# A change to a kernel

A Trainium2 kernel in Tile for eight cores. Each change is traced through the code before it is run; then its result is given, and at the end why.

## The inputs

From the reference program:

~~~python
D_MODEL = 1024
BATCH = 1
SEQ = 512
DEPTH = 1
HG_HEADS = 8
HG_DK = 128
HG_DV = D_MODEL // HG_HEADS
HG_KW = HG_HEADS * HG_DK
HG_VW = HG_HEADS * HG_DV
CHUNK = 64
CV_WIDTH = D_MODEL
CV_GROUPS = 8
CONV_K = 3
PROJ_WIDTHS = (HG_KW, HG_KW, HG_VW, HG_VW, CV_WIDTH, CV_WIDTH, CV_WIDTH, D_MODEL, D_MODEL)
PROJ_W = sum(PROJ_WIDTHS)
SPLIT_IDX = tuple(int(v) for v in np.cumsum(PROJ_WIDTHS)[:-1])
N_KEYS = 128
N_EXPERTS = N_KEYS * N_KEYS
PK_HEADS = 8
PK_DKEY = 256
PK_HALF = PK_DKEY // 2
PK_TOPK = 16
PEER_BLOCK = 128
PLE_DIM = 256
LN_EPS = 1e-5
RMS_EPS = 1e-6
ALPHA = (2.0 * DEPTH) ** 0.25
BETA = (8.0 * DEPTH) ** -0.25
kernel_name = "hybrid_hgrn2_shortconv_peer_deepnorm"
_drawn_inputs = setup_float32
def setup_float32(seed: int = 0) -> dict:
    key = jax.random.key(0)
    ks = jax.random.split(key, 20)
    f32 = jnp.float32
    nrm = lambda k, shape, s: jax.random.normal(k, shape, f32) * s
    return {
        "x": nrm(ks[0], (BATCH, SEQ, D_MODEL), 1.0),
        "p": nrm(ks[1], (DEPTH, BATCH, SEQ, PLE_DIM), 1.0),
        "w_in": nrm(ks[2], (DEPTH, D_MODEL, PROJ_W), D_MODEL ** -0.5),
        "lb_param": nrm(ks[3], (DEPTH + 1, HG_KW), 0.5),
        "hg_norm_g": 1.0 + nrm(ks[4], (DEPTH, HG_VW), 0.02),
        "conv_w": nrm(ks[5], (DEPTH, CONV_K, CV_WIDTH), CONV_K ** -0.5),
        "conv_b": nrm(ks[6], (DEPTH, CV_WIDTH), 0.02),
        "w_branch_a": nrm(ks[7], (DEPTH, HG_VW, D_MODEL), BETA * HG_VW ** -0.5),
        "w_branch_b": nrm(ks[8], (DEPTH, CV_WIDTH, D_MODEL), BETA * CV_WIDTH ** -0.5),
        "w_out": nrm(ks[9], (DEPTH, D_MODEL, D_MODEL), BETA * D_MODEL ** -0.5),
        "ln1_g": 1.0 + nrm(ks[10], (DEPTH, D_MODEL), 0.02),
        "ln1_b": nrm(ks[11], (DEPTH, D_MODEL), 0.02),
        "pk_w_q": nrm(ks[12], (DEPTH, D_MODEL, PK_HEADS * PK_DKEY), D_MODEL ** -0.5),
        "pk_sub_keys": nrm(ks[13], (DEPTH, PK_HEADS, 2, N_KEYS, PK_HALF), PK_HALF ** -0.5),
        "pk_u": nrm(ks[14], (DEPTH, N_EXPERTS, D_MODEL), D_MODEL ** -0.5),
        "pk_v": nrm(ks[15], (DEPTH, N_EXPERTS, D_MODEL), BETA),
        "ln2_g": 1.0 + nrm(ks[16], (DEPTH, D_MODEL), 0.02),
        "ln2_b": nrm(ks[17], (DEPTH, D_MODEL), 0.02),
        "ple_w_gate": nrm(ks[18], (DEPTH, D_MODEL, D_MODEL), D_MODEL ** -0.5),
        "ple_w_proj": nrm(ks[19], (DEPTH, PLE_DIM, D_MODEL), PLE_DIM ** -0.5),
    }
def setup_float32(seed=0):
    import zlib
    import numpy as np
    out = dict(_drawn_inputs(seed))
    spreads = {}
    factors = {'hg_norm_g': 5.348, 'conv_b': 4.018, 'ln2_g': 3.176, 'ln2_b': 3.194}
    for name, (base, spread) in spreads.items():
        noise = np.random.default_rng([zlib.crc32(name.encode()), seed]).standard_normal(out[name].shape)
        drawn = base * np.exp(spread * noise) if base else spread * noise
        out[name] = __import__('jax').numpy.asarray(drawn.astype(out[name].dtype))
    for name, factor in factors.items():
        out[name] = (out[name] * factor).astype(out[name].dtype)
    return out
def setup_inputs():
    return {k: jnp.asarray(v).astype(jnp.bfloat16) for k, v in setup_float32(0).items()}
~~~

## The kernel

This version passes the check below. Parts that the changes do not touch are left out, as marked.

~~~python
import numpy as np
import concourse.bass as bass
from concourse import mybir
from concourse.kernels.custom_comms import mesh
BF = mybir.dt.bfloat16
F32 = mybir.dt.float32
I32 = mybir.dt.int32
F16 = mybir.dt.float16
F32R = mybir.dt.float32r
A = mybir.AluOpType
AF = mybir.ActivationFunctionType
AX = mybir.AxisListType.X
ET = mybir.EngineType
ALPHA = 2.0 ** 0.25
LN_EPS = 1e-5
RMS_EPS = 1e-6
ALL = ("core_a", "core_b", "hbm")
GROUPS = [list(range(8))]
SYNC = mybir.DependencyInfo(mybir.DependencyClass.Sync, mybir.DependencyReason.DATA)
def input_shard_spec():
    return {
        "p": (None, None, ALL, None),
# ... lines 23 to 33 left out
def kernel(tc, ins, outs):
    with tc.manual_schedule(engines={ET.PE, ET.DVE, ET.Activation, ET.Pool, ET.SP}):
        _body(tc, ins, outs)
def _body(tc, ins, outs):
    nc = tc.nc
    V, S, G, T, SY = nc.vector, nc.scalar, nc.gpsimd, nc.tensor, nc.sync
    out = outs[0]
    with (
        tc.tile_pool(name="sb", bufs=1) as sb,
        tc.tile_pool(name="db", bufs=2) as db,
        tc.tile_pool(name="dr", bufs=1, space=bass.MemoryType.DRAM) as dr,
        tc.tile_pool(name="pp", bufs=1, space=bass.MemoryType.PSUM) as pp,
    ):
        def ps(tag, shape=(128, 512), dt=F32):
            return pp.tile(list(shape), dt, name=f"ps{tag}", tag=f"p{tag}")
        def gate(dma, inst):
            tc.add_manual_dep(dma.ins, inst.ins.name, SYNC, reason="hold a bulk load back")
        def f5(name, dt=F32, w=512, keep=False):
            if keep:
                return sb.tile([128, w], dt, name=name)
            return sb.tile([128, w], dt, name=name, tag="b" if dt in (BF, F16) else "f", bufs=3 if dt in (BF, F16) else 8)
        xs = sb.tile([128, 4, 1024], BF, name="xs", tag="xs")
        xr = ins["x"][0].rearrange("(m p) d -> p m d", p=128)
        vec = sb.tile([8, 128], BF, name="vec")
        vec1 = sb.tile([32, 128], BF, name="vec1")
        wrm = sb.tile([128, 512], BF, name="wrm")
        V.memset(wrm[:], 0.0)
        def warm(n, tag):
            pw = ps(tag)
            for _ in range(n):
                T.matmul(pw[:], lhsT=wrm[:, 0:128], rhs=wrm[:], start=True, stop=True)
        warm(6, 7)
        def load_x(lo, hi):
            SY.dma_start(out=xs[:, :, lo:hi], in_=xr[:, :, lo:hi])
        load_x(0, 256)
        load_x(256, 512)
        S.dma_start(out=vec[0:2, :], in_=ins["lb_param"][:, :])
        S.dma_start(out=vec[2:3, :], in_=ins["hg_norm_g"][:, :])
        S.dma_start(out=vec[3:6, :], in_=ins["conv_w"][0])
        S.dma_start(out=vec[6:7, :], in_=ins["conv_b"][:, :])
        pid = SY.partition_id()
        wi = sb.tile([128, 8, 1152], BF, name="wi", tag="wi")
        wir = ins["w_in"][0].rearrange("(k p) c -> p k c", p=128)
        GQ, GF, GV, GO, GCB, GCC, GCH, GGA, GGB = range(9)
        def load_wi(g, ks):
            SY.dma_start(out=wi[:, ks, g * 128:(g + 1) * 128], in_=wir[:, ks, bass.ds(pid * 128 + g * 1024, 128)])
# ... lines 80 to 87 left out
        w8 = sb.tile([128, 4, 8, 128], BF, name="w8", tag="w8")
        wa, wb = w8[:, 0], w8[:, 1]
        SY.dma_start(out=wb, in_=ins["w_branch_b"][0].rearrange("(p k) c -> p k c", p=128))
        SY.dma_start(out=wa, in_=ins["w_branch_a"][0].rearrange("(p k) c -> p k c", p=128))
        u = sb.tile([128, 16, 1024], BF, name="u", tag="uv")
        ur = ins["pk_u"][0].rearrange("(a p) d -> p a d", p=128)
        def load_u(a):
            return SY.dma_start(out=u[:, a * 2:(a + 1) * 2, :], in_=ur[:, a * 2:(a + 1) * 2, :])
        def load_ua(a):
            return SY.dma_start(out=u[:, a, :], in_=ur[:, a, :])
        wo = sb.tile([128, 8, 1024], BF, name="wo", tag="wo")
        wor = ins["w_out"][0].rearrange("(k p) c -> p k c", p=128)
        def load_wo(k):
            return SY.dma_start(out=wo[:, k, :], in_=wor[:, k, :])
# ... lines 102 to 105 left out
        ident = sb.tile([128, 128], BF, name="ident")
        G.memset(ident[:], 1.0)
        G.affine_select(ident[:], ident[:], [[1, 128]], A.is_equal, 0.0, base=0, channel_multiplier=-1)
        ident = ident[:]
        identf = sb.tile([128, 128], F32, name="identf")
        V.memset(identf[:], 1.0 / 1024)
        G.affine_select(identf[:], identf[:], [[1, 128]], A.is_equal, 0.0, base=0, channel_multiplier=-1)
        ones128 = sb.tile([128, 128], BF, name="ones128")
        V.memset(ones128[:], 1.0 / 128)
        scanm = sb.tile([128, 8, 64], BF, name="scanm")
        V.memset(scanm[:], 1.0)
        V.memset(scanm[:, :, 0:1], 0.0)
        mask01 = sb.tile([128, 128], BF, name="mask01")
        V.memset(mask01[:], 1.0)
        eps_r = sb.tile([128, 1], F32, name="eps_r")
        V.memset(eps_r[:], RMS_EPS)
        eps_l = sb.tile([128, 1], F32, name="eps_l")
        V.memset(eps_l[:], LN_EPS)
        onef = sb.tile([128, 1], F32, name="onef")
        V.memset(onef[:], 1.0)
        cu = sb.tile([128, 514], F32, name="cu", tag="cu")
# ... lines 127 to 130 left out
        ident16 = sb.tile([128, 128], F16, name="ident16")
        G.tensor_copy(ident16[:], ident)
        pairm = sb.tile([128, 2, 64], F32, name="pairm")
# ... lines 134 to 136 left out
        sel = sb.tile([128, 8, 16], BF, name="sel")
# ... lines 138 to 141 left out
        ident2 = sb.tile([128, 64], F16, name="ident2")
        G.tensor_scalar(ident2[:], pairm[:, 0:64], 1024.0, None, op0=A.mult)
        ones16 = sb.tile([128, 128], F16, name="ones16")
        G.memset(ones16[:], 1.0)
        eps8 = sb.tile([128, 1], F32, name="eps8")
        G.memset(eps8[:], 8 * LN_EPS)
        onesk = sb.tile([128, 128], F32, name="onesk")
        G.memset(onesk[:], 1.0 / 1024)
        xT = sb.tile([128, 8, 512], BF, name="xT", tag="xT")
        def xt(k):
            pt = ps((0, 1, 2, 3, 6, 7, 0, 1)[k], (128, 4, 128), BF)
            for m in range(4):
                T.transpose(pt[:, m, :], xs[:, m, k * 128:(k + 1) * 128], ident)
            if k % 2 == 0:
                V.tensor_copy(xT[:, k, :], pt[:].rearrange("p m t -> p (m t)"))
            else:
                S.activation(xT[:, k, :], pt[:].rearrange("p m t -> p (m t)"), AF.Copy)
        def zmm(z, g, ks):
            for k in ks:
                i = T.matmul(z[:], lhsT=wi[:, k, g * 128:(g + 1) * 128], rhs=xT[:, k, :], start=(k == 0), stop=(k == 7))
            return i
# ... lines 163 to 171 left out
        cv = sb.tile([128, 8], F32, name="cv")
        V.tensor_copy(cv[:, 0:2], pv[:, 0:2])
        V.tensor_scalar(cv[:, 2:7], pv[:, 2:7], 0.5, None, op0=A.mult)
        c12 = sb.tile([128, 2], F32, name="c12")
        V.tensor_tensor(c12[:, 0:1], cv[:, 0:1], cv[:, 1:2], op=A.subtract)
        S.activation(c12[:, 1:2], c12[:, 0:1], AF.Tanh, scale=0.5)
        c1 = sb.tile([128, 1], F32, name="c1")
        c2 = sb.tile([128, 1], F32, name="c2")
        c2n = sb.tile([128, 1], F32, name="c2n")
# ... lines 181 to 194 left out
        eb = f5("eb", keep=True)
# ... lines 196 to 215 left out
        vv = sb.tile([128, 4, 128], F16, name="vv", tag="s_vv")
# ... lines 217 to 226 left out
        ket = sb.tile([128, 4, 128], F16, name="ket", tag="s_ket")
# ... lines 228 to 239 left out
        st = sb.tile([128, 2, 128], F32, name="st")
        sbf = sb.tile([128, 7, 128], F16, name="sbf")
        at = sb.tile([128, 4, 128], F16, name="at", tag="s_at")
# ... lines 243 to 263 left out
        for c_ in cv2:
            S.activation(sgo[:, c_], sgo[:, c_], AF.Ln, bias=onef[:])
        for c_ in cv2:
            S.activation(sgo[:, c_], sgo[:, c_], AF.Exp, scale=-1.0)
        V.scalar_tensor_tensor(y1[:], cu[:, 1:513], cv[:, 4:5], y1[:], op0=A.mult, op1=A.add)
        yall = sb.tile([128, 8, 512], BF, name="yall", tag="yall")
        oall = sb.tile([128, 8, 512], F16, name="oall", tag="xs")
        mT = sb.tile([128, 8, 64], BF, name="mT")
# ... lines 272 to 283 left out
        cc3.remote_dma_broadcast_einops(yall[:], yc[:], remote_sem=cc3.sems[0], repeat="R (j k) f -> S (R j) k f", sizes={"k": 8})
        cc3.wait_inc(cc3.sems[0], 16, acquire=[yall[:]])
        zga = ps(4)
        zmm(zga, GGA, range(4))
# ... lines 288 to 290 left out
        for c_ in cv2:
# ... lines 292 to 296 left out
        for c_ in cv2:
            S.activation(lms[:, c_], pms[:, c_], AF.Ln, bias=eps_r[:])
        for c_ in cv2:
# ... lines 300 to 305 left out
        for j, c_ in enumerate(cv2):
            cc3.remote_dma_broadcast_einops(oall[:, :, c_], of[:, c_], remote_sem=cc3.sems[1 + j], repeat="R (j k) f -> S (R j) k f", sizes={"k": 8})
            cc3.wait_inc(cc3.sems[1 + j], 16, acquire=[oall[:, :, c_]])
        S.preload_act_table_set("exp_and_others")
        sga = f5("sga", keep=True)
# ... lines 311 to 319 left out
        xo = sb.tile([128, 512], BF, name="xo", tag="s_at")
# ... lines 321 to 323 left out
        uT = sb.tile([128, 8, 2048], BF, name="uT", tag="uT")
        ucount = [0]
        banks = [6, 7]
        def fill_t(bank):
# ... lines 328 to 330 left out
            for k in range(8):
                T.transpose(pt[:, k, :], u[:, a, k * 128:(k + 1) * 128], ident)
            def evac(eng):
                es = slice(a * 128, (a + 1) * 128)
                if eng == "S":
                    S.activation(uT[:, :, es], pt[:], AF.Copy)
                else:
                    V.tensor_copy(uT[:, :, es], pt[:])
            return evac
        def fill(n, eng="V"):
            for _ in range(n):
                if ucount[0] < 16:
                    fill_t(banks[ucount[0] % len(banks)])(eng)
        pvb = ps(1, (128, 32), BF)
        T.transpose(pvb[:], vec1[:], ident[0:32, 0:32])
        cv1 = sb.tile([128, 32], F32, name="cv1")
# ... lines 347 to 362 left out
        cc3.remote_dma_broadcast_einops(mT[:], mg[:].rearrange("p (s t) -> p s t", s=8), remote_sem=cc3.sems[3], rearrange="R P S F -> S P R F")
        cc3.wait_inc(cc3.sems[3], 16, acquire=[mT[:]])
        cm3.__exit__(None, None, None)
        load_ua(0)
# ... lines 367 to 370 left out
        wq = sb.tile([128, 8, 256], BF, name="wq")
        SY.dma_start(out=wq[:], in_=ins["pk_w_q"][0].rearrange("(k p) c -> p k c", p=128))
        sk = sb.tile([128, 2, 128], BF, name="sk")
        SY.dma_start(out=sk[:], in_=ins["pk_sub_keys"][0, 0].rearrange("s k d -> k s d"))
        warm(8, 4)
        y = sb.tile([128, 512], F16, name="y16")
        ysq = f5("ysq")
        stt = sb.tile([128, 2, 3], F32, name="stt")
        pst = ps(1, (128, 3))
# ... lines 380 to 382 left out
        for j, js in enumerate(halves):
            for k in range(8):
                for h in range(2):
                    T.matmul(pms[j][h * 64:(h + 1) * 64, :], lhsT=mT[:, k, :], rhs=wo[:, k, h * 512 + j * 256:h * 512 + j * 256 + 256],
                             start=(k == 0), stop=(k == 7))
            V.scalar_tensor_tensor(y[:, js], xo[:, js], ALPHA, pms[j][:], op0=A.mult, op1=A.add, accum_out=stt[:, j, 0:1])
            S.activation(ysq[:, js], y[:, js], AF.Square, accum_out=stt[:, j, 1:2])
            V.tensor_scalar(stt[:, j, 2:3], stt[:, j, 0:1], -1.0, None, op0=A.mult)
        ev = [fill_t(6), fill_t(7)]
        ev[0]("V")
        for j in range(2):
            T.matmul(pst[:], lhsT=pairm, rhs=stt[:, j, :], start=False, stop=(j == 1), skip_group_check=True)
        rs1 = sb.tile([128, 1], F32, name="rs1")
        mv = sb.tile([128, 3], F32, name="mv")
        V.tensor_copy(mv[:], pst[:])
        ev[1]("V")
        ev = [fill_t(5), fill_t(0)]
        S.activation(rs1[:], mv[:, 0:1], AF.Ln, scale=mv[:, 2:3], bias=mv[:, 1:2])
        S.activation(rs1[:], rs1[:], AF.Exp, scale=-0.5)
        dg = sb.tile([128, 2, 64], F16, name="dg")
# ... lines 403 to 406 left out
        x1o = sb.tile([128, 8, 64], F16, name="x1o")
        x1T = sb.tile([128, 8, 8, 64], F16, name="x1T", tag="xT")
        pxs = [[ps(t_, (128, 2, 64)) for t_ in tt] for tt in ((3, 4), (2, 1))]
        for h in range(2):
            hs = slice(h * 64, (h + 1) * 64)
            for c_ in range(2):
                for k in range(2):
                    kk = c_ * 2 + k
                    T.matmul(pxs[h][c_][:, k, :], lhsT=y[hs, kk * 128:(kk + 1) * 128], rhs=dg[hs, 0, :], start=(k == 0), stop=False, skip_group_check=True)
                T.matmul(pxs[h][c_][:], lhsT=ones16[hs], rhs=dg[hs, 1, :].unsqueeze(1).broadcast_to([64, 2, 64]), start=False, stop=True,
                         skip_group_check=True)
        for h in range(2):
            for k in range(2):
                g_ = h * 4 + k
                V.tensor_scalar(x1o[:, g_, :], pxs[h][0][:, k, :], gT[:, g_:g_ + 1], bT[:, g_:g_ + 1], op0=A.mult, op1=A.add)
                i_x1 = S.activation(x1o[:, g_ + 2, :], pxs[h][1][:, k, :], AF.Identity, scale=gT[:, g_ + 2:g_ + 3], bias=bT[:, g_ + 2:g_ + 3])
        pieces = [slice(0, 2), slice(2, 5), slice(5, 8)]
        cmx = tc.collective(replica_groups=GROUPS, shared_outs=[x1T[:, :, c_, :] for c_ in pieces], sems=3, stream="x")
        ccx = cmx.__enter__()
        for i, c_ in enumerate(pieces):
            ccx.remote_dma_broadcast_einops(x1T[:, :, c_, :].rearrange("p r k t -> p r (k t)"), x1o[:, c_].rearrange("p k t -> p (k t)"),
                                            remote_sem=ccx.sems[i], repeat="R P F -> S P R F")
            ccx.wait_inc(ccx.sems[i], 16, acquire=[x1T[:, :, c_, :]])
        cmx.__exit__(None, None, None)
        S.preload_act_table_set("gelu_and_others")
        gate(load_ua(7), i_x1)
        for a in range(4, 8):
            load_u(a)
        wp = w8[:, 2:4].rearrange("p k b c -> p k (b c)")
        SY.dma_start(out=wp, in_=ins["ple_w_proj"][0].rearrange("(k p) c -> p k c", p=128))
        po = sb.tile([64, 256], BF, name="po")
        SY.dma_start(out=po[:], in_=ins["p"][0, 0])
        def prep():
            ppo = ps(0, (128, 2, 64), BF)
            for k in range(2):
                T.transpose(ppo[:, k, :], po[:, k * 128:(k + 1) * 128], ident[0:64, 0:64])
            poT = sb.tile([128, 2, 64], BF, name="poT")
            V.tensor_copy(poT[:], ppo[:])
            H(1)
            pproj = sb.tile([128, 2, 256], F32, name="pproj", tag="sga")
            ppj = ps(0, (128, 2, 256))
            for j in range(2):
                for k in range(2):
                    for n in range(4):
                        T.matmul(ppj[n * 32:(n + 1) * 32, j, :], lhsT=poT[:, k, j * 32:(j + 1) * 32],
                                 rhs=wp[:, k, n * 256:(n + 1) * 256], start=(k == 0), stop=(k == 1), tile_position=(0, n * 32))
            S.activation(pproj[:], ppj[:], AF.Copy, scale=0.5)
            H(1)
            return pproj
        iorev = sb.tile([128, 2, 128], I32, name="iorev")
        G.iota(iorev[:], [[0, 2], [-1, 128]], base=127, channel_multiplier=0)
        NC = 70
        posrev = sb.tile([128, NC], I32, name="posrev")
# ... lines 460 to 462 left out
        io16 = sb.tile([128, 16], BF, name="io16")
        G.iota(io16[:], [[-1, 16]], base=15, channel_multiplier=0, allow_small_or_imprecise_dtypes=True)
        iotab = sb.tile([128, 128, 16], BF, name="iotab")
        G.iota(iotab[:], [[-1, 128], [0, 16]], base=127, channel_multiplier=0, allow_small_or_imprecise_dtypes=True)
        ev = [fill_t(6), fill_t(7), fill_t(5)]
        for e_ in ev:
            e_("V")
        qhT = sb.tile([128, 2, 4, 8, 16], F16, name="qhT", tag="cu")
        pqh = [ps(0), ps(1)]
        for c_ in pieces:
            if c_.start == 2:
                psk = ps(3, (128, 2, 128), BF)
                for s_ in range(2):
                    T.transpose(psk[:, s_, :], sk[:, s_, :], ident)
                skT = sb.tile([128, 2, 128], BF, name="skT")
                V.tensor_copy(skT[:], psk[:])
            for s_ in range(2):
                for k in range(c_.start, c_.stop):
                    T.matmul(pqh[s_][:], lhsT=wq[:, k, s_ * 128:(s_ + 1) * 128], rhs=x1T[:, :, k, :], start=(k == 0), stop=(k == 7))
        for s_ in range(2):
            S.activation(qhT[:, s_].rearrange("p q r t -> p r q t"), pqh[s_][:].rearrange("p (r q t) -> p r q t", r=8, q=4), AF.Copy)
        v = sb.tile([128, 16, 1024], BF, name="v", tag="uv")
        vr = ins["pk_v"][0].rearrange("(a p) d -> p a d", p=128)
        hT = sb.tile([128, 16, 512], BF, name="hT", tag="wo")
        hs_ = {"n": 0}
        def H(n=2):
            for _ in range(n):
                a, half = divmod(hs_["n"], 2)
                if a >= 16:
                    return
                hs_["n"] += 1
                if half == 0:
                    if ucount[0] <= a:
                        fill(a + 1 - ucount[0], "S")
                    hs_["ph"] = ps(2 + a % 2)
                ph = hs_["ph"]
                for k in range(half * 4, half * 4 + 4):
                    i_ = T.matmul(ph[:], lhsT=uT[:, k, a * 128:(a + 1) * 128], rhs=x1T[:, :, k, :], start=(k == 0), stop=(k == 7))
                if half == 1:
                    S.activation(hT[:, a, :], ph[:], AF.Gelu)
                    if a % 2 == 1:
                        b = a // 2
                        gate(SY.dma_start(out=v[:, b * 2:(b + 1) * 2, :], in_=vr[:, b * 2:(b + 1) * 2, :]), i_)
        H()
        pscs = []
        for qq in range(2):
            psc = ps(4 + qq, (128, 2, 2, 128))
            for q in range(2):
                for s_ in range(2):
                    T.matmul(psc[:, q, s_, :], lhsT=qhT[:, s_, qq * 2 + q].rearrange("p r t -> p (r t)"), rhs=skT[:, s_, :], start=True, stop=True)
                pscs.append(psc[:, q])
        pks = [None] * 4
        prs = [None] * 4
        def topk(q):
            i = q % 2
            sp = db.tile([128, 2, 128], I32, name="sp")
# ... lines 519 to 521 left out
            tp = db.tile([128, 2, 16], F32, name="tp")
            sr = db.tile([128, 2, 128], F32, name="sr")
            for s_ in range(2):
                V.max(tp[:, s_, 0:8], spf[:, s_, :])
                yield
            for s_ in range(2):
                V.match_replace(sr[:, s_, :], tp[:, s_, 0:8], spf[:, s_, :], -1e30)
                yield
            for s_ in range(2):
                V.max(tp[:, s_, 8:16], sr[:, s_, :])
                yield
            cd = db.tile([128, NC], F32, name="cd")
            for (lo, a0, na, nb) in ((0, 0, 2, 16), (32, 2, 6, 5), (62, 8, 8, 1)):
                V.tensor_tensor(cd[:, lo:lo + na * nb].rearrange("p (a b) -> p a b", b=nb),
                                tp[:, 0, a0:a0 + na].unsqueeze(2).broadcast_to([128, na, nb]),
                                tp[:, 1, 0:nb].unsqueeze(1).broadcast_to([128, na, nb]), op=A.add)
                yield
            iv = db.tile([128, 2, 16], I32, name="iv")
            V.tensor_scalar(iv[:], tp[:].bitcast(I32), 127, None, op0=A.bitwise_and)
            yield
            cp = db.tile([128, NC], I32, name="cp")
# ... lines 543 to 545 left out
            t16 = db.tile([128, 16], F32, name="t16")
            cr = db.tile([128, NC], F32, name="cr")
# ... lines 548 to 553 left out
            nb_ = db.tile([128, 2], F32, name="nb_")
            V.tensor_scalar(nb_[:, 0:1], t16[:, 0:1], -0.5, None, op0=A.mult)
            tw = db.tile([128, 16], F32, name="tw")
            S.activation(tw[:], t16[:], AF.Tanh, scale=0.5, bias=nb_[:, 0:1])
            yield
            ab = db.tile([128, 2, 16], I32, name="ab")
# ... lines 560 to 563 left out
            ivb = db.tile([128, 2, 16], BF, name="ivb")
            V.tensor_copy(ivb[:], iv[:])
            yield
            eq = db.tile([128, 2, 16, 16], BF, name="eq")
# ... lines 568 to 572 left out
            isel = db.tile([128, 2, 16], F32, name="isel")
            V.reduce_sum(isel[:], eq[:], axis=AX)
            yield
            den = db.tile([128, 16], F32, name="den")
            V.tensor_scalar(den[:], tw[:], -1.0, 1.0, op0=A.mult, op1=A.add)
            yield
            pk = db.tile([128, 16, 3], BF, name="pk")
# ... lines 580 to 582 left out
            yield
            V.scalar_tensor_tensor(tw[:], tw[:], 1.0, den[:], op0=A.add, op1=A.mult, accum_out=nb_[:, 1:2])
            yield
            V.reciprocal(nb_[:, 1:2], nb_[:, 1:2])
            yield
            V.tensor_scalar(pk[:, :, 2], tw[:], nb_[:, 1:2], None, op0=A.mult)
            pr = db.tile([16, 8, 48], BF, name="pr", bufs=4)
            mesh.tile_mesh_alltoall_device(tc, pr[:], pk[:].rearrange("p k w -> p (k w)"), "R (S t) f -> S t R f",
                                           {"S": 8, "t": 16}, replica_groups=GROUPS, stream=f"e{q}")
            prs[q] = pr
            yield
        def inter(gens, every, todo):
            gens, todo, n = list(gens), list(todo), 0
            while gens:
                for g in list(gens):
# ... lines 598 to 601 left out
                    n += 1
                    if n % every == 0 and todo:
                        todo.pop(0)()
            for t_ in todo:
                t_()
        scr = sb.tile([128, 4, 128, 16], BF, name="scr", tag="wi")
        grs = [sb.tile([128, 2, 8, 16, 16], BF, name=f"grs{i}", tag=t_) for i, t_ in enumerate(("xs", "yall"))]
        ens = [None] * 4
        gr = [None] * 4
        def entr(qq):
            pen = ps(4 + qq, (128, 2, 3, 16), BF)
            for i in range(2):
                pv_ = prs[qq * 2 + i][:].rearrange("t r (k w) -> t w (r k)", w=3)
                for w_ in range(3):
                    T.transpose(pen[:, i, w_, :], pv_[:, w_, :], ident[0:16, 0:16])
            en = db.tile([128, 2, 3, 16], BF, name="en")
            V.tensor_copy(en[:], pen[:])
            ens[qq * 2], ens[qq * 2 + 1] = en[:, 0], en[:, 1]
        def onehot(q, part=None):
            if part is None:
                for i in range(3):
                    onehot(q, i)
                return
            en = ens[q]
            ea, ebt = scr[:, 0], scr[:, 1]
# ... lines 627 to 632 left out
        def gmat(q, t4):
            ea, ebt, gs = scr[:, 0], scr[:, 1], scr[:, 2 + q % 2]
            pg = ps((6, 7, 0, 1)[t4], (128, 4, 128))
            for t in range(4):
                T.matmul(pg[:, t, :], lhsT=ebt[:, :, t4 * 4 + t], rhs=ea[:, :, t4 * 4 + t], start=True, stop=True)
            S.activation(gs[:, :, t4 * 4:t4 * 4 + 4].rearrange("p i t -> p t i"), pg[:], AF.Copy)
        def gsend(q):
            g_ = grs[q // 2][:, q % 2]
            mesh.tile_mesh_alltoall_device(tc, g_.rearrange("p r i t -> p r (i t)"), scr[:, 2 + q % 2].rearrange("p (c i) t -> p c (i t)", c=8),
                                           replica_groups=GROUPS, stream=f"g{q}")
            gr[q] = g_
        hv = hT[:].rearrange("p a (r q t) -> p a r q t", r=8, q=4)
        pqs = sb.tile([128, 2, 16, 8, 16], BF, name="pqs", tag="w8")
        def pmul(q, lo, hi):
            V.tensor_tensor(pqs[:, q % 2, lo:hi], hv[:, lo:hi, :, q, :], gr[q][:, :, lo:hi, :].rearrange("p r i t -> p i r t"), op=A.mult)
        def h2():
            H(2)
        def fh():
            H(1)
            fill(2, "S")
            H(1)
        pproj = None
        inter((topk(0), topk(1)), 13, [fh] * 5)
        fill(16, "S")
        inter((topk(2), topk(3)), 13, [h2, h2, lambda: entr(0), h2, h2])
        pproj = prep()
        onehot(0)
        H(4)
# ... lines 661 to 675 left out
        late = sb.tile([128, 16384], BF, name="late", tag="uT")
        wg = late[:, 0:8192].rearrange("p (k c) -> p k c", k=8)
        wgr = ins["ple_w_gate"][0].rearrange("(k p) c -> p k c", p=128)
        x2Ts = [sb.tile([128, 8, 32], BF, name=f"x2T{i}") for i in range(2)]
        lst = {}
        gbr = sb.tile([128, 8, 2, 32], BF, name="gbr", tag="y16")
        G.tensor_copy(gbr[:], cv1[:, 16:32].rearrange("p (s k) -> p k s", s=2).unsqueeze(3).broadcast_to([128, 8, 2, 32]))
        def wide(name, parts=128):
            return sb.tile([128, 1024], BF, name=name, tag="f", bufs=8)[0:parts]
        wgc = wide("wgc").rearrange("p (k c) -> p k c", k=8)
        ggr = wide("ggr", 32)
        gwr = wide("gwr", 64)
        bwt = sb.tile([128, 2, 256], BF, name="bwt", tag="s_vv")
        cat3 = sb.tile([128, 2, 3, 32], F32, name="cat3")
        G.memset(cat3[:], 0.0)
        pp16 = sb.tile([128, 2, 256], F16, name="pp16", tag="mT")
        G.tensor_copy(pp16[:], pproj[:])
        mhalf = sb.tile([128, 16], F32, name="mhalf")
        G.memset(mhalf[:], -0.5)
        onepm = sb.tile([128, 2], F32, name="onepm")
        G.memset(onepm[:, 0:1], 1.0 / 1024)
        G.memset(onepm[:, 1:2], -1.0 / 1024)
        units = [[(0, 512), (512, 512)]] * 3 + [[(0, 512), (512, 256), (768, 256)]]
        def pv_mm(q, lo, hi):
            for i in range(lo, hi):
                h, a = divmod(i, 16)
                c0, w = units[q][h]
                if a == 0:
                    lst["py"] = ps((4 if q % 2 == 0 else 2) + h % 2, (128, w))
                i_ = T.matmul(lst["py"][:], lhsT=pqs[:, q % 2, a].rearrange("p r t -> p (r t)"), rhs=v[:, a, c0:c0 + w],
                              start=(a == 0), stop=(a == 15))
                if a == 15:
                    reduce_(q, h, c0, w)
            return i_
        falls = [late[:, 8192 + j * 2048:10240 + j * 2048].rearrange("p (r c) -> p r c", r=8) for j in range(2)]
        rys = [late[:, 14336 + i * 1024:15360 + i * 1024] for i in range(2)]
        hp = [slice(n * 32, (n + 1) * 32) for n in range(4)]
        def reduce_(q, h, c0, w):
            yv = late[:, 12288 + (q % 2) * 1024 + c0:12288 + (q % 2) * 1024 + c0 + w]
            S.activation(yv, lst["py"][:], AF.Copy)
            dst = rys[q % 2][:, c0:c0 + w]
            if q < 3:
                mesh.tile_mesh_alltoall_device(tc, dst, yv, "R (S t) f -> S (R t) f", {"S": 8, "t": 16},
                                               replica_groups=GROUPS, stream=f"r{q}{h}")
                return
            if h == 0:
                lst["cm"] = tc.collective(replica_groups=GROUPS,
                                          shared_outs=[rys[1][:, c_:c_ + w_] for c_, w_ in units[3]] + [f_[p_] for f_ in falls for p_ in hp],
                                          sems=11, stream="tail")
                lst["cc"] = lst["cm"].__enter__()
            cc_ = lst["cc"]
            cc_.remote_dma_broadcast_einops(dst, yv, remote_sem=cc_.sems[h], rearrange="R (S t) f -> S (R t) f",
                                            sizes={"S": 8, "t": 16})
            cc_.wait_inc(cc_.sems[h], 16, acquire=[dst])
        def ysum(q, b0, b1):
            if b0 == 0:
                lst["sy"] = ps(0, (128, 8, 16))
            for b in range(b0, b1):
                T.matmul(lst["sy"][:, b, :], lhsT=rys[q % 2][:, b * 128:(b + 1) * 128], rhs=sel, start=True, stop=True)
        def bt(ap, w):
            return ap.unsqueeze(w).broadcast_to([128, 8, 16])
        def ln2(q):
            z = db.tile([128, 8, 16], F32, name="z")
            lst["z"] = z
            sq2 = db.tile([128, 8, 16], F32, name="sq2")
            lo = (q - 2) * 16
            cat = db.tile([128, 2, 16], F32, name="cat") if q < 2 else cat3[:, :, 0, 0:16]
            V.scalar_tensor_tensor(z[:], x1o[:, :, q * 16:(q + 1) * 16], ALPHA, lst["sy"][:],
                                   op0=A.mult, op1=A.add)
            S.activation(sq2[:], z[:], AF.Square)
            if q >= 2:
                V.tensor_tensor(x2Ts[1][:, :, lo:lo + 16], z[:], bt(gT2, 2), op=A.mult)
            V.reduce_sum(cat[:, 0, :], z[:].rearrange("p b t -> p t b"), axis=AX)
            V.reduce_sum(cat[:, 1, :], sq2[:].rearrange("p b t -> p t b"), axis=AX)
            lst["cat"] = cat
        def ln2b(q):
            z = lst["z"]
            pst2 = ps(1, (128, 2, 16))
            T.matmul(pst2[:], lhsT=onesk[:], rhs=lst["cat"][:], start=True, stop=True)
            m2 = db.tile([128, 3, 16], F32, name="m2")
            V.tensor_copy(m2[:, 0:2, :], pst2[:])
            V.tensor_tensor(m2[:, 2, :], m2[:, 0, :], m2[:, 0, :], op=A.mult)
            V.scalar_tensor_tensor(m2[:, 1, :], m2[:, 1, :], LN_EPS, m2[:, 2, :], op0=A.add, op1=A.subtract)
            G.tensor_tensor(m2[:, 1, :], m2[:, 1, :], mhalf[:], op=A.pow)
            V.tensor_tensor(z[:], z[:], bt(m2[:, 0, :], 1), op=A.subtract)
            V.tensor_tensor(z[:], z[:], bt(gT2, 2), op=A.mult)
            V.tensor_tensor(z[:], z[:], bt(m2[:, 1, :], 1), op=A.mult)
            V.tensor_tensor(x2Ts[0][:, :, q * 16:(q + 1) * 16], z[:], bt(bT2, 2), op=A.add)
        def gate_mm(j, k0, k1):
            if (j, k0) == (1, 0):
                lst["pg"], lst["px"] = ps(4, (128, 256)), ps(5, (128, 256))
            for k in range(k0, k1):
                for n in range(4):
                    T.matmul(lst["pg"][hp[n]], lhsT=x2Ts[j][:, k, :], rhs=wg[:, k, n * 256:(n + 1) * 256],
                             start=(k == 0), stop=(j == 0 and k == 7), tile_position=(0, n * 32), skip_group_check=True)
        def gate_px(j, n0, n1):
            if j == 0:
                lst["pg"], lst["px"] = ps(6, (128, 256)), ps(7, (128, 256))
            for half in range(2):
                for n in range(n0, n1):
                    T.matmul(lst["px"][hp[n], half * 128:(half + 1) * 128], lhsT=x2Ts[j][:, n * 2 + half, :], rhs=ident,
                             start=(half == 0), stop=(j == 0), tile_position=(0, n * 32), skip_group_check=True)
        def store(j, n, eng):
            ov = out[0].rearrange("(r x) c -> x r c", r=8)[j * 32:(j + 1) * 32]
            return eng.dma_start(out=ov[:, :, n * 256:(n + 1) * 256], in_=falls[j][n * 32:(n + 1) * 32, :, :])
        def ld_wg(k, i_):
            gate(SY.dma_start(out=wg[:, k * 2:k * 2 + 2, :], in_=wgr[:, k * 2:k * 2 + 2, :]), i_)
        ld_wg(0, pv_mm(0, 0, 12))
        for t4 in range(4):
            gmat(2, t4)
        gsend(2)
        pmul(1, 0, 16)
        onehot(3)
        ld_wg(1, pv_mm(0, 12, 20))
        ld_wg(2, pv_mm(0, 20, 28))
        ld_wg(3, pv_mm(0, 28, 32))
        SY.dma_start(out=wgc, in_=wgr[:, :, bass.ds(pid * 128, 128)])
        SY.dma_start(out=ggr, in_=ins["ln2_g"][0:1, :].broadcast_to([32, 1024]))
        for n in range(4):
            SY.dma_start(out=bwt[hp[n], 1, :], in_=ins["ln2_b"][0:1, n * 256:(n + 1) * 256].broadcast_to([32, 256]))
        def gw_mm():
            pgw = ps(6, (64, 128))
            for k in range(8):
                T.matmul(pgw[:], lhsT=gbr[:, k].rearrange("p s t -> p (s t)"), rhs=wgc[:, k, :], start=(k == 0), stop=(k == 7))
            gwl = sb.tile([64, 128], BF, name="gwl")
            S.activation(gwl[:], pgw[:], AF.Copy)
            mesh.tile_mesh_allgather_device(tc, gwr.rearrange("p (r c) -> p r c", r=8), gwl[:], "R P F -> S P R F", replica_groups=GROUPS,
                                            stream="gw")
            for n in range(4):
                SY.dma_start(out=bwt[hp[n], 0, :], in_=gwr[32:64, n * 256:(n + 1) * 256])
            V.tensor_tensor(bgp[:], pproj[:, 1, :], bwt[:, 1, :], op=A.add)
        bgp = f5("bgp", w=256)
        for q in range(1, 4):
            pmul(q + 1, 0, 16) if q < 3 else None
            pv_mm(q, 0, 4)
            if q == 1:
                for t4 in range(4):
                    gmat(3, t4)
                gsend(3)
            pv_mm(q, 4, 12)
            ysum(q - 1, 0, 8)
            ln2(q - 1)
            pv_mm(q, 12, 20)
            if q < 3:
                ln2b(q - 1)
            if q == 2:
                gw_mm()
            if q < 3:
                pv_mm(q, 20, 32)
        pv_mm(3, 20, 38)
        ysum(3, 0, 4)
        pv_mm(3, 38, 46)
        cc_ = lst["cc"]
        zs = sb.tile([128, 2, 6, 16], F32, name="zs", tag="eb")
        def z3(b0, b1, z_, zq_):
            V.scalar_tensor_tensor(z_, x1o[:, b0:b1, 48:64], ALPHA, lst["sy"][:, b0:b1], op0=A.mult, op1=A.add)
            S.activation(zq_, z_, AF.Square)
        def x3(b0, b1, z_):
            V.tensor_tensor(x2Ts[1][:, b0:b1, 16:32], z_, gT2[:, b0:b1].unsqueeze(2).broadcast_to([128, b1 - b0, 16]), op=A.mult)
        ysum(3, 4, 6)
        pv_mm(3, 46, 48)
        z3(0, 6, zs[:, 0], zs[:, 1])
        x3(0, 6, zs[:, 0])
        for i in range(2):
            V.reduce_sum(cat3[:, i, 0, 16:32], zs[:, i].rearrange("p b t -> p t b"), axis=AX)
        gate_px(0, 0, 4)
        gate_mm(0, 0, 8)
        pg0, px0 = lst["pg"], lst["px"]
        t0 = sb.tile([128, 2, 256], F16, name="t0", tag="s_ket")
        V.tensor_tensor(t0[:, 1], pproj[:, 0, :], px0[:], op=A.add)
        S.activation(t0[:, 0], pg0[:], AF.Tanh, scale=0.5)
        pst, psq = ps(1, (128, 34)), ps(2, (128, 1))
        pst2, pst3 = pst[0:32, 0:32], pst[:, 32:34]
        def eps_mm():
            for n in range(4):
                T.matmul(psq[hp[n], 0:1], lhsT=onesk[:, 0:32], rhs=eps8[:], start=True, stop=False, tile_position=(0, n * 32), skip_group_check=True)
        def stat_mm(i, s0, s1):
            for s_ in range(s0, s1):
                for n in range(4):
                    T.matmul((pst3, psq)[i][hp[n]], lhsT=cat3[:, i, s_], rhs=onepm[:, 0:2 - i], start=(i == 0 and s_ == 0), stop=(s_ == 2),
                             tile_position=(0, n * 32), skip_group_check=True)
                if i == 0:
                    T.matmul(pst2, lhsT=onesk[:, 0:32], rhs=cat3[:, 0, s_], start=False, stop=(s_ == 2), tile_position=(0, 0),
                             skip_group_check=True)
        eps_mm()
        gate_mm(1, 0, 1)
        ysum(3, 6, 8)
        zl, zql = cat3[:, 0, 1:3, 16:32], cat3[:, 1, 1:3, 16:32]
        z3(6, 8, zl, zql)
        V.tensor_tensor(t0[:, 0], t0[:, 0], pp16[:, 0], op=A.mult)
        x3(6, 8, zl)
        fo0 = f5("fo0", BF, w=256)
        V.tensor_tensor(fo0[:], t0[:, 0], t0[:, 1], op=A.add)
        def bcast(j, fo):
            for n in range(4):
                cc_.remote_dma_broadcast_einops(falls[j][hp[n]], fo[hp[n]], remote_sem=cc_.sems[3 + j * 4 + n], repeat="R P F -> S P R F")
        def stores(j, engs, lo=0, hi=4):
            for n in range(lo, hi):
                cc_.wait_inc(cc_.sems[3 + j * 4 + n], 16, acquire=[falls[j][hp[n]]])
                d_ = store(j, n, engs[n % 2])
            return d_
        bcast(0, fo0)
        stat_mm(0, 0, 1)
        stat_mm(1, 0, 1)
        gate_mm(1, 1, 4)
        stat_mm(0, 1, 3)
        stat_mm(1, 1, 3)
        gate_mm(1, 4, 8)
        gate_px(1, 0, 4)
        pg1, px1 = lst["pg"], lst["px"]
        m3 = sb.tile([128, 3], F32, name="m3")
        ngm = sb.tile([32, 32], BF, name="ngm")
        V.tensor_scalar(m3[:, 1:2], pst3[:, 0:1], pst3[:, 1:2], psq[:, 0:1], op0=A.mult, op1=A.add)
        G.tensor_tensor(m3[:, 2:3], m3[:, 1:2], mhalf[:, 0:1], op=A.pow)
        V.tensor_scalar(ngm[:], pst2, -1.0 / 32, None, op0=A.mult)
        for o_, src in ((pg1, gwr), (px1, ggr)):
            for n in range(4):
                T.matmul(o_[hp[n]], lhsT=ngm[:], rhs=src[0:32, n * 256:(n + 1) * 256], start=False, stop=True, tile_position=(0, n * 32),
                         skip_group_check=True)
        stores(0, (SY, SY), 0, 2)
        t1 = f5("t1", w=256)
        V.scalar_tensor_tensor(t1[:], pg1[:], m3[:, 2:3], bwt[:, 0], op0=A.mult, op1=A.add)
        t2 = sb.tile([128, 2, 256], F16, name="t2", tag="s_at")
        S.activation(t2[:, 0], t1[:], AF.Tanh, scale=0.5)
        V.scalar_tensor_tensor(t2[:, 1], px1[:], m3[:, 2:3], bgp[:], op0=A.mult, op1=A.add)
        V.tensor_tensor(t2[:, 0], t2[:, 0], pp16[:, 1], op=A.mult)
        fo1 = f5("fo1", BF, w=256)
        i_fo1 = V.tensor_tensor(fo1[:], t2[:, 0], t2[:, 1], op=A.add)
        bcast(1, fo1)
        gate(stores(0, (SY, SY), 2, 4), i_fo1)
        stores(1, (SY, S))
        lst["cm"].__exit__(None, None, None)
~~~

## The check

Each version is built for the chip and then run in the instruction-level simulator with its race detector on. The run must end, and the outputs must be finite and agree with the reference within bounds. A version can fail by a data race, a semaphore race, a deadlock, NaN or inf, wrong values, a read of memory that it has not written, or a refusal by the build. The simulator fills memory that was never written with NaN and refuses most reads of bytes that still belong to an earlier tile. Tile gives a tile its slot at its first write; tiles of one tag take their slots in the order in which the code first writes them, while other ready work may be reordered; a deadlock over slots is found when the kernel is built.

## Change 1, to the kernel above

~~~diff
--- before.py
+++ after.py
@@ -686,7 +686,7 @@
         ggr = wide("ggr", 32)
         gwr = wide("gwr", 64)
         bwt = sb.tile([128, 2, 256], BF, name="bwt", tag="s_vv")
-        cat3 = sb.tile([128, 2, 3, 32], F32, name="cat3")
+        cat3 = sb.tile([128, 2, 2, 32], F32, name="cat3")
         G.memset(cat3[:], 0.0)
         pp16 = sb.tile([128, 2, 256], F16, name="pp16", tag="mT")
         G.tensor_copy(pp16[:], pproj[:])
@@ -695,7 +695,7 @@
         onepm = sb.tile([128, 2], F32, name="onepm")
         G.memset(onepm[:, 0:1], 1.0 / 1024)
         G.memset(onepm[:, 1:2], -1.0 / 1024)
-        units = [[(0, 512), (512, 512)]] * 3 + [[(0, 512), (512, 256), (768, 256)]]
+        units = [[(0, 512), (512, 512)]] * 3 + [[(0, 512), (512, 384), (896, 128)]]
         def pv_mm(q, lo, hi):
             for i in range(lo, hi):
                 h, a = divmod(i, 16)
@@ -762,6 +762,8 @@
             V.tensor_tensor(z[:], z[:], bt(m2[:, 1, :], 1), op=A.mult)
             V.tensor_tensor(x2Ts[0][:, :, q * 16:(q + 1) * 16], z[:], bt(bT2, 2), op=A.add)
         def gate_mm(j, k0, k1):
+            if (j, k0) == (0, 0):
+                lst["pg"] = ps(6, (128, 256))
             if (j, k0) == (1, 0):
                 lst["pg"], lst["px"] = ps(4, (128, 256)), ps(5, (128, 256))
             for k in range(k0, k1):
@@ -770,11 +772,12 @@
                              start=(k == 0), stop=(j == 0 and k == 7), tile_position=(0, n * 32), skip_group_check=True)
         def gate_px(j, n0, n1):
             if j == 0:
-                lst["pg"], lst["px"] = ps(6, (128, 256)), ps(7, (128, 256))
+                lst["px"] = ps(7, (128, 256)), ps(2, (128, 256))
             for half in range(2):
                 for n in range(n0, n1):
-                    T.matmul(lst["px"][hp[n], half * 128:(half + 1) * 128], lhsT=x2Ts[j][:, n * 2 + half, :], rhs=ident,
-                             start=(half == 0), stop=(j == 0), tile_position=(0, n * 32), skip_group_check=True)
+                    px_ = lst["px"][half][hp[n], 0:128] if j == 0 else lst["px"][hp[n], half * 128:(half + 1) * 128]
+                    T.matmul(px_, lhsT=x2Ts[j][:, n * 2 + half, :], rhs=ident,
+                             start=(half == 0 or j == 0), stop=(j == 0), tile_position=(0, n * 32), skip_group_check=True)
         def store(j, n, eng):
             ov = out[0].rearrange("(r x) c -> x r c", r=8)[j * 32:(j + 1) * 32]
             return eng.dma_start(out=ov[:, :, n * 256:(n + 1) * 256], in_=falls[j][n * 32:(n + 1) * 32, :, :])
@@ -822,29 +825,37 @@
                 gw_mm()
             if q < 3:
                 pv_mm(q, 20, 32)
-        pv_mm(3, 20, 38)
+        pv_mm(3, 20, 34)
         ysum(3, 0, 4)
-        pv_mm(3, 38, 46)
         cc_ = lst["cc"]
-        zs = sb.tile([128, 2, 6, 16], F32, name="zs", tag="eb")
+        zs = sb.tile([128, 2, 8, 16], F32, name="zs", tag="eb")
         def z3(b0, b1, z_, zq_):
             V.scalar_tensor_tensor(z_, x1o[:, b0:b1, 48:64], ALPHA, lst["sy"][:, b0:b1], op0=A.mult, op1=A.add)
             S.activation(zq_, z_, AF.Square)
         def x3(b0, b1, z_):
             V.tensor_tensor(x2Ts[1][:, b0:b1, 16:32], z_, gT2[:, b0:b1].unsqueeze(2).broadcast_to([128, b1 - b0, 16]), op=A.mult)
-        ysum(3, 4, 6)
-        pv_mm(3, 46, 48)
-        z3(0, 6, zs[:, 0], zs[:, 1])
-        x3(0, 6, zs[:, 0])
+        def red(i, b0, b1, dst):
+            V.reduce_sum(dst, zs[:, i, b0:b1].rearrange("p b t -> p t b"), axis=AX)
+        z3(0, 4, zs[:, 0, 0:4], zs[:, 1, 0:4])
+        x3(0, 4, zs[:, 0, 0:4])
         for i in range(2):
-            V.reduce_sum(cat3[:, i, 0, 16:32], zs[:, i].rearrange("p b t -> p t b"), axis=AX)
+            red(i, 0, 4, zs[:, i, 7])
+        pv_mm(3, 34, 48)
+        gate_mm(0, 0, 5)
+        ysum(3, 4, 7)
+        z3(4, 7, zs[:, 0, 4:7], zs[:, 1, 4:7])
+        x3(4, 7, zs[:, 0, 4:7])
+        for i in range(2):
+            red(i, 4, 8, cat3[:, i, 0, 16:32])
+        gate_mm(0, 5, 8)
         gate_px(0, 0, 4)
-        gate_mm(0, 0, 8)
         pg0, px0 = lst["pg"], lst["px"]
         t0 = sb.tile([128, 2, 256], F16, name="t0", tag="s_ket")
-        V.tensor_tensor(t0[:, 1], pproj[:, 0, :], px0[:], op=A.add)
         S.activation(t0[:, 0], pg0[:], AF.Tanh, scale=0.5)
-        pst, psq = ps(1, (128, 34)), ps(2, (128, 1))
+        for half, e_ in enumerate((V, G)):
+            c_ = slice(half * 128, (half + 1) * 128)
+            e_.tensor_tensor(t0[:, 1, c_], pproj[:, 0, c_], px0[half][:, 0:128], op=A.add)
+        pst, psq = ps(1, (128, 34)), ps(3, (128, 1))
         pst2, pst3 = pst[0:32, 0:32], pst[:, 32:34]
         def eps_mm():
             for n in range(4):
@@ -852,18 +863,18 @@
         def stat_mm(i, s0, s1):
             for s_ in range(s0, s1):
                 for n in range(4):
-                    T.matmul((pst3, psq)[i][hp[n]], lhsT=cat3[:, i, s_], rhs=onepm[:, 0:2 - i], start=(i == 0 and s_ == 0), stop=(s_ == 2),
+                    T.matmul((pst3, psq)[i][hp[n]], lhsT=cat3[:, i, s_], rhs=onepm[:, 0:2 - i], start=(i == 0 and s_ == 0), stop=(s_ == 1),
                              tile_position=(0, n * 32), skip_group_check=True)
-                if i == 0:
-                    T.matmul(pst2, lhsT=onesk[:, 0:32], rhs=cat3[:, 0, s_], start=False, stop=(s_ == 2), tile_position=(0, 0),
-                             skip_group_check=True)
+        def mean_mm(s0, s1):
+            for s_ in range(s0, s1):
+                T.matmul(pst2, lhsT=onesk[:, 0:32], rhs=cat3[:, 0, s_], start=False, stop=(s_ == 1), tile_position=(0, 0), skip_group_check=True)
         eps_mm()
         gate_mm(1, 0, 1)
-        ysum(3, 6, 8)
-        zl, zql = cat3[:, 0, 1:3, 16:32], cat3[:, 1, 1:3, 16:32]
-        z3(6, 8, zl, zql)
+        ysum(3, 7, 8)
+        zl, zql = cat3[:, 0, 1:2, 16:32], cat3[:, 1, 1:2, 16:32]
+        z3(7, 8, zl, zql)
         V.tensor_tensor(t0[:, 0], t0[:, 0], pp16[:, 0], op=A.mult)
-        x3(6, 8, zl)
+        x3(7, 8, zl)
         fo0 = f5("fo0", BF, w=256)
         V.tensor_tensor(fo0[:], t0[:, 0], t0[:, 1], op=A.add)
         def bcast(j, fo):
@@ -878,8 +889,9 @@
         stat_mm(0, 0, 1)
         stat_mm(1, 0, 1)
         gate_mm(1, 1, 4)
-        stat_mm(0, 1, 3)
-        stat_mm(1, 1, 3)
+        stat_mm(0, 1, 2)
+        stat_mm(1, 1, 2)
+        mean_mm(0, 2)
         gate_mm(1, 4, 8)
         gate_px(1, 0, 4)
         pg1, px1 = lst["pg"], lst["px"]
~~~

### Trace

1. The diff, hunk by hunk.
   - `cat3` shrinks from `[128, 2, 3, 32]` to `[128, 2, 2, 32]` F32.
   - `units[3]` becomes `(0,512), (512,384), (896,128)`. This sets the PSUM width of `py`, the `yv` and `dst` columns and `shared_outs`.
   - `gate_mm` allocates `ps(6)` itself for `(j, k0) == (0, 0)`.
   - `gate_px` for j = 0 makes `lst["px"]` a pair of tiles, `ps(7)` and `ps(2)`, one per half, each written at columns 0:128.
   - The q = 3 tail is reordered: `zs` grows to 8 slots, `red` is added, and `z3`/`x3` run on blocks 0-4, 4-7 and 7-8.
   - The `t0[:, 1]` add is split into two halves, on `V` and on `G`. `psq` moves from `ps(2)` to `ps(3)`.
   - `stat_mm` stops at `s_ == 1`. The `pst2` matmuls move into `mean_mm`, called once as `mean_mm(0, 2)`.

2. Unit widths. In `pv_mm`, h = 0 covers i = 0..15 (bank 2), h = 1 covers 16..31 (bank 3) and h = 2 covers 32..47 (bank 2 again, by `2 + h % 2`). Width 384 takes 1536 bytes of a 2 KiB bank. The columns 0..511, 512..895 and 896..1023 tile 1024 exactly. `shared_outs` is built from the same `units[3]`, giving three entries plus eight `falls` pieces, which is 11 and matches `sems=11`. `cc_.sems[h]` uses 0..2 and `bcast` uses 3..10. This closes.

3. Does each `ysum` read columns that have been requested by then? `ysum(3, 0, 4)` reads columns 0..511, sent at i = 15. `ysum(3, 4, 7)` reads 512..895, sent at i = 31, inside `pv_mm(3, 20, 34)`. `ysum(3, 7, 8)` reads 896..1023, sent at i = 47, at the end of `pv_mm(3, 34, 48)`. Each send is followed by `cc_.wait_inc(cc_.sems[h], 16, acquire=[dst])` on exactly those columns. This closes.

4. `zs`, with 8 slots. Bytes per partition are 2·8·16·4 = 1024. The tag `eb` was created by `f5("eb", keep=True)` at 512 F32, or 2048 bytes, so it fits. `z3(0, 4, ...)` writes slots 0..3 of both planes. `red(i, 0, 4, zs[:, i, 7])` writes their sum into slot 7, and `z3(4, 7, ...)` writes slots 4..6. `red(i, 4, 8, cat3[:, i, 0, 16:32])` then sums slots 4..7, which is blocks 4, 5 and 6 plus the partial sum of 0..3. Slot 7 is written before that read, and no block is counted twice. Plane 1 is filled by `S.activation(zq_, z_, AF.Square)` over the same slots. This closes by those writes.

5. `cat3`, with 2 slots. Slot 0 columns 0:16 come from `ln2(2)`, and columns 16:32 come from the second `red`. Slot 1 columns 16:32 come from `z3(7, 8, zl, zql)` with shape `[128, 1, 16]`. Slot 1 columns 0:16 stay zero from `G.memset(cat3[:], 0.0)`. `stat_mm(i, 0, 1)` and `stat_mm(i, 1, 2)` cover s_ = 0, 1, and `stop` lands on 1. No index 2 remains. This closes.

6. Does the moved `pst2` group lose its accumulation state? For each quadrant, `stat_mm(0, 0, 1)` issues `start=True` into `pst3`, clearing that quadrant's bits in bank 1. Later `stat_mm` writes set only columns 32:34. `mean_mm(0, 2)` writes columns 0:32 of partitions 0..31 with `start=False`. Its first trip finds clear bits and overwrites; its second adds. The Trainium skill states that a matmul without `first_mm` overwrites where the bit is clear and accumulates where it is set. No later start falls into bank 1, so this closes.

7. Bank reuse. `gate_mm(0, 0, 5)` allocates bank 6, last used by `pgw` in `gw_mm`, which is copied out to `gwl`. `gate_mm(0, 5, 8)` does not reallocate, and `stop` comes at k = 7. `gate_px(0, 0, 4)` then takes banks 7 and 2. Bank 2 held `py` of h = 2, whose last reader is the copy into `yv` in `reduce_(3, 2, ...)` at i = 47, issued earlier. `psq` takes bank 3, whose `py` of h = 1 was copied out at i = 31. Slot order in the code is old tile, its reader, new tile, so no slot cycle appears.

8. `gate_px` for j = 0: `px_ = lst["px"][half][hp[n], 0:128]`, with `start=(half == 0 or j == 0)`. Halves 0 and 1 are in different banks, so each start clears only its own bank and quadrant. For j = 1, `gate_mm(1, 0, 1)` has already set `lst["px"]` to a single tile `ps(5)`, and the j == 1 branch slices it by columns as before. `px0 = lst["px"]` is taken before that replacement, so `px0[half]` is one of the two j = 0 tiles. This closes.

9. The split add: `for half, e_ in enumerate((V, G)):` then `e_.tensor_tensor(t0[:, 1, c_], pproj[:, 0, c_], px0[half][:, 0:128], op=A.add)`.
   - Trip half = 0: the engine is `V`, the output is `t0[:, 1, 0:128]` in SBUF, the first input is `pproj` in SBUF (`sb` pool, tag `sga`) and the second is `px0[0]`, bank 7. VectorE takes one PSUM input, which is legal.
   - Trip half = 1: the engine is `G`, which `_body` binds with `G, ... = ..., nc.gpsimd, ...`. The output and `pproj` are in SBUF. The second input is `px0[1]`, the tile from `ps(2, (128, 256))`.

10. Is `px0[1]` really in PSUM, and could another engine take the instruction? `ps` returns `pp.tile(...)`, and `pp` is opened with `space=bass.MemoryType.PSUM`. The matmuls of `gate_px` write it, and TensorE can write nowhere else. The call is made on `nc.gpsimd` explicitly, not through an engine-agnostic form, so nothing moves it to VectorE. No copy to SBUF stands between. The Trainium skill's PSUM page states that GpSimd cannot touch PSUM at all and that any GpSimd op with a PSUM operand fails the back end's verifier. The suspicion holds on every schedule, because the operand's memory and engine are fixed in the code.

11. Other `G` instructions in the printed tail for comparison: `G.tensor_tensor(m3[:, 2:3], m3[:, 1:2], mhalf[:, 0:1], op=A.pow)` and the similar one on `m2` use only SBUF tiles. `G.tensor_copy(pp16[:], pproj[:])` does too. The illegal operand is therefore confined to the new line.

12. Weighing. The column split, the partial sums, the two-slot statistics and the bank moves all close. The one fault is the GpSimd read of PSUM bank 2 in the second trip of the new loop. It is met while the kernel is built, ahead of anything the simulator could show, and depends on no timing. The lines left out do not bear on it. The forecast is a refusal by the build.

Verdict before the run: the build refuses it (chance of passing: 2 in 100).

### Result

The version was refused by the build.

~~~text
ValueError: I-1838 (InstTensorTensor): ins[1], tensor 'ps2_1826', is in PSUM, which the Pool engine (nc.gpsimd) cannot read or write, and the compiler refuses it. Issue this instruction on nc.vector or nc.scalar, or give it a tensor in SBUF
~~~

## Trying a fix

Steps 9 and 10 found it: 'ps2_1826' is the ps(2) tile px0[1], ins[1] of InstTensorTensor I-1838, issued on G in trip half = 1. The add can move to an engine that reads PSUM; VectorE already does half 0. No other printed G line has a PSUM operand.

~~~diff
--- before.py
+++ after.py
@@ -853,7 +853,7 @@
         t0 = sb.tile([128, 2, 256], F16, name="t0", tag="s_ket")
         S.activation(t0[:, 0], pg0[:], AF.Tanh, scale=0.5)
-        for half, e_ in enumerate((V, G)):
+        for half in range(2):
             c_ = slice(half * 128, (half + 1) * 128)
-            e_.tensor_tensor(t0[:, 1, c_], pproj[:, 0, c_], px0[half][:, 0:128], op=A.add)
+            V.tensor_tensor(t0[:, 1, c_], pproj[:, 0, c_], px0[half][:, 0:128], op=A.add)
         pst, psq = ps(1, (128, 34)), ps(3, (128, 1))
         pst2, pst3 = pst[0:32, 0:32], pst[:, 32:34]
~~~

Both adds now run on VectorE with one PSUM input each, and the column split, the two banks and the partial sums stay. No space or count changes. The remaining risk is a fault that the refusal hid, in the reordered tail: bank turns of 2, 3 and 6, the shared sums in bank 1, or the 384 and 128 column sends. The recount of those finds none, so a pass is likely. Chance of passing: 88 in 100.

The patched version passed the check.

The pass confirms that the refusal came from the Pool operand alone and that the check finds no second fault behind it; the patched version was not run on a chip. The patch cures the fault: `V` reads both banks. It gives up the hand-over of half 1 to `G`, so the adds no longer run on two engines. Another place to mend is a ScalarE copy of `px0[1]` to SBUF before the Pool add; no run tested that.

## Why change 1 failed

The rule that decides the case is that Pool can neither read nor write PSUM. It is in the message, and the Trainium skill's PSUM page says the same of GpSimd. Before the change these lines were protected because one `V.tensor_tensor` added the whole of `px0`, and VectorE may take one PSUM input.

On a chip. The build refuses this version, so no program exists and nothing reaches a chip.

The trace in hindsight. The forecast was right, and by the true cause. Steps 9 and 10 decided it, and they hold.

The refusal by itself settled only the Pool operand. The patched version ran the resized sends, the `zs` partial sums, the two-slot statistics and the bank moves together, and passed. That agrees with steps 2 to 8, though no run tested any of them alone.

To carry over. When a change hands part of a VectorE instruction to `nc.gpsimd`, trace every operand back to the pool that made it: one PSUM input is legal on VectorE and refused on Pool.
